# Reordering of the TensorE opening of the input-projection phase: warm-up matmuls, token-block transposes and the first small-projection accumulations

A Trainium2 kernel in Tile, reviewed for correctness before it was run.

## The reference

~~~python
import math
import jax, jax.numpy as jnp
from jax import lax
import numpy as np
D_MODEL = 1024
BATCH = 1
SEQ = 512
DEPTH = 1
N_META = 16
BLOCK_Q = 128
RMS_EPS = 1e-6
MLA_HEADS = 16
MLA_Q_RANK = 256
MLA_KV_RANK = 128
MLA_NOPE_DIM = 64
MLA_ROPE_DIM = 32
MLA_V_DIM = 64
MLA_WIDTH = MLA_HEADS * MLA_V_DIM
MLA_SCALE = 1.0 / math.sqrt(MLA_NOPE_DIM + MLA_ROPE_DIM)
ROPE_THETA = 10000.0
FOX_HEADS = 16
FOX_HEAD_DIM = 64
FOX_WIDTH = FOX_HEADS * FOX_HEAD_DIM
FOX_SCALE = 1.0 / math.sqrt(FOX_HEAD_DIM)
IN_SPLITS = (MLA_Q_RANK, MLA_KV_RANK, MLA_ROPE_DIM, MLA_WIDTH,
             FOX_WIDTH, FOX_WIDTH, FOX_WIDTH, FOX_HEADS, FOX_WIDTH,
             D_MODEL, D_MODEL)
IN_WIDTH = sum(IN_SPLITS)
kernel_name = 'hybrid_mla_fox_gated_merge'
def rmsnorm(x, g):
    xf = x.astype(jnp.float32)
    y = xf * lax.rsqrt(jnp.mean(xf * xf, axis=-1, keepdims=True) + RMS_EPS)
    return (y * g.astype(jnp.float32)).astype(x.dtype)
def rope(x, pos):
    half = x.shape[-1] // 2
    inv_freq = ROPE_THETA ** (-jnp.arange(half, dtype=jnp.float32) / half)
    ang = pos.astype(jnp.float32)[:, None] * inv_freq[None, :]
    cos, sin = jnp.cos(ang), jnp.sin(ang)
    x1 = x[..., :half].astype(jnp.float32)
    x2 = x[..., half:].astype(jnp.float32)
    return jnp.concatenate([x1 * cos - x2 * sin, x1 * sin + x2 * cos], axis=-1).astype(x.dtype)
def causal_block_attention(q, k, v, scale, cum=None):
    B, H, L, _ = q.shape
    n_real = L - N_META
    nb = n_real // BLOCK_Q
    key_pos = jnp.arange(L)
    def attend(qb, qpos, cq=None):
        s = jnp.einsum('bhqd,bhkd->bhqk', qb, k, preferred_element_type=jnp.float32) * scale
        if cq is not None:
            s = s + (cq[..., :, None] - cum[:, :, None, :])
        s = jnp.where(key_pos[None, :] <= qpos[:, None], s, -jnp.inf)
        p = jax.nn.softmax(s, axis=-1)
        return jnp.einsum('bhqk,bhkd->bhqd', p.astype(v.dtype), v)
    out_meta = attend(q[:, :, :N_META], key_pos[:N_META],
                      None if cum is None else cum[:, :, :N_META])
    def to_blocks(a):
        a = a[:, :, N_META:]
        a = a.reshape((B, H, nb, BLOCK_Q) + a.shape[3:])
        return jnp.moveaxis(a, 2, 0)
    xs = (to_blocks(q), key_pos[N_META:].reshape(nb, BLOCK_Q))
    if cum is not None:
        xs = xs + (to_blocks(cum),)
    out_real = lax.map(lambda args: attend(*args), xs)
    out_real = jnp.moveaxis(out_real, 0, 2).reshape(B, H, n_real, v.shape[-1])
    return jnp.concatenate([out_meta, out_real], axis=2)
def setup_inputs(seed: int = 0) -> dict:
    key = jax.random.key(seed)
    ks = jax.random.split(key, 13)
    f32 = jnp.float32
    def gain(k, n):
        return 1.0 + 0.1 * jax.random.normal(k, (DEPTH, n), f32)
    def dense(k, fan_in, fan_out):
        return jax.random.normal(k, (DEPTH, fan_in, fan_out), f32) * fan_in ** -0.5
    return {
        'x': jax.random.normal(ks[0], (BATCH, SEQ, D_MODEL), f32),
        'meta_tokens': jax.random.normal(ks[1], (N_META, D_MODEL), f32),
        'pre_norm_g': gain(ks[2], D_MODEL),
        'w_in': dense(ks[3], D_MODEL, IN_WIDTH),
        'fox_forget_b': jax.random.uniform(ks[4], (DEPTH, FOX_HEADS), f32, 1.0, 4.0),
        'mla_q_norm_g': gain(ks[5], MLA_Q_RANK),
        'mla_kv_norm_g': gain(ks[6], MLA_KV_RANK),
        'w_uq': dense(ks[7], MLA_Q_RANK, MLA_HEADS * (MLA_NOPE_DIM + MLA_ROPE_DIM)),
        'w_ukv': dense(ks[8], MLA_KV_RANK, MLA_HEADS * (MLA_NOPE_DIM + MLA_V_DIM)),
        'w_br_mla': dense(ks[9], MLA_WIDTH, D_MODEL),
        'w_br_fox': dense(ks[10], FOX_WIDTH, D_MODEL),
        'w_out': dense(ks[11], D_MODEL, D_MODEL),
        'post_norm_g': gain(ks[12], D_MODEL),
    }
def reference(x, meta_tokens, pre_norm_g, w_in, fox_forget_b, mla_q_norm_g, mla_kv_norm_g,
              w_uq, w_ukv, w_br_mla, w_br_fox, w_out, post_norm_g):
    B, S, D = x.shape
    L = S + N_META
    pos = jnp.arange(L)
    h = jnp.concatenate([jnp.broadcast_to(meta_tokens[None].astype(x.dtype), (B, N_META, D)), x], axis=1)
    split_idx = np.cumsum(IN_SPLITS)[:-1].tolist()
    def fox_heads(t):
        return t.reshape(B, L, FOX_HEADS, FOX_HEAD_DIM).transpose(0, 2, 1, 3)
    for l in range(DEPTH):
        u = rmsnorm(h, pre_norm_g[l])
        proj = u @ w_in[l]
        (cq, ckv, k_pe_raw, z_mla, fq, fk, fv, f_logit, z_fox, gate_a, gate_b) = jnp.split(proj, split_idx, axis=-1)
        q = (rmsnorm(cq, mla_q_norm_g[l]) @ w_uq[l]).reshape(B, L, MLA_HEADS, MLA_NOPE_DIM + MLA_ROPE_DIM).transpose(0, 2, 1, 3)
        kv = (rmsnorm(ckv, mla_kv_norm_g[l]) @ w_ukv[l]).reshape(B, L, MLA_HEADS, MLA_NOPE_DIM + MLA_V_DIM).transpose(0, 2, 1, 3)
        q_nope, q_pe = q[..., :MLA_NOPE_DIM], q[..., MLA_NOPE_DIM:]
        k_nope, v_mla = kv[..., :MLA_NOPE_DIM], kv[..., MLA_NOPE_DIM:]
        k_pe = rope(k_pe_raw, pos)[:, None]
        q_m = jnp.concatenate([q_nope, rope(q_pe, pos)], axis=-1)
        k_m = jnp.concatenate([k_nope, jnp.broadcast_to(k_pe, (B, MLA_HEADS, L, MLA_ROPE_DIM))], axis=-1)
        o_mla = causal_block_attention(q_m, k_m, v_mla, MLA_SCALE)
        o_mla = o_mla.transpose(0, 2, 1, 3).reshape(B, L, MLA_WIDTH)
        y_mla = (o_mla * jax.nn.silu(z_mla)) @ w_br_mla[l]
        log_f = jax.nn.log_sigmoid((f_logit + fox_forget_b[l]).astype(jnp.float32)).transpose(0, 2, 1)
        cum = jnp.cumsum(log_f, axis=-1)
        o_fox = causal_block_attention(fox_heads(fq), fox_heads(fk), fox_heads(fv), FOX_SCALE, cum)
        o_fox = o_fox.transpose(0, 2, 1, 3).reshape(B, L, FOX_WIDTH)
        y_fox = (o_fox * jax.nn.silu(z_fox)) @ w_br_fox[l]
        mixed = (jax.nn.sigmoid(gate_a) * y_mla + jax.nn.sigmoid(gate_b) * y_fox) @ w_out[l]
        h = h + rmsnorm(mixed, post_norm_g[l])
    return h[:, N_META:]
_drawn_inputs = setup_inputs
def setup_inputs(seed=0):
    import zlib
    import numpy as np
    out = dict(_drawn_inputs(seed))
    spreads = {}
    factors = {}
    for name, (base, spread) in spreads.items():
        noise = np.random.default_rng([zlib.crc32(name.encode()), seed]).standard_normal(out[name].shape)
        drawn = base * np.exp(spread * noise) if base else spread * noise
        out[name] = __import__('jax').numpy.asarray(drawn.astype(out[name].dtype))
    for name, factor in factors.items():
        out[name] = (out[name] * factor).astype(out[name].dtype)
    return out
~~~

## The kernel before

This version passed the check below.

Parts that the change does not touch are left out, as marked.

~~~python
import math
from contextlib import ExitStack, nullcontext
import numpy as np
import concourse.bass as bass
import concourse.tile as tile
from concourse import mybir
from concourse.masks import make_identity
from concourse._compat import with_exitstack
F32 = mybir.dt.float32
F32R = mybir.dt.float32r
F16 = mybir.dt.float16
BF16 = mybir.dt.bfloat16
I32 = mybir.dt.int32
AF = mybir.ActivationFunctionType
ALU = mybir.AluOpType
AX = mybir.AxisListType
PSUM = bass.MemoryType.PSUM
DRAM = bass.MemoryType.DRAM
D = 1024
S = 512
META = 16
L = S + META
NH = 16
KD = D // 128
EPS = 1e-6
R_Q = 256
R_KV = 128
NOPE = 64
ROPE = 32
HD = 64
THETA = 10000.0
O_CQ, O_ZM, O_FQ, O_FK, O_FV, O_F, O_ZF, O_GA, O_GB = 0, 416, 1440, 2464, 3488, 4512, 4528, 5552, 6576
NSM = R_Q + R_KV + ROPE + NH
SC_MLA = 1.0 / math.sqrt(NOPE + ROPE)
SC_FOX = 1.0 / math.sqrt(HD)
NEG = -1.0e30
PSCALE = 512.0
GRP = ((0, 1, 2), (3,))
SF_STEP = 272
PN_STEP = 5
HALF = 272
ROW = 64
# ... lines 43 to 45 left out
def block_kernel(ctx: ExitStack, tc: tile.TileContext, x, meta_tokens, pre_norm_g, w_in, fox_forget_b,
# ... lines 47 to 56 left out
    const = ctx.enter_context(tc.tile_pool(name="const", bufs=1))
    dram = ctx.enter_context(tc.tile_pool(name="dram", bufs=1, space=DRAM))
    ident = const.tile([128, 128], F32, tag="ident", name="ident")
    make_identity(nc, ident)
    eps_t = const.tile([128, 32], F32, tag="eps", name="eps_t")
    nc.gpsimd.memset(eps_t[:, 0:1], EPS)
    nc.gpsimd.memset(eps_t[:, 1:2], 4.0 * EPS)
    uT0 = [const.tile([128, KD, ROW + L - META], F32R, tag=n, name=n) for n in ("uTh", "uTl")]
    uTh, uTl = (t[:, :, ROW - META :] for t in uT0)
    padp = ctx.enter_context(tc.tile_pool(name="padp", bufs=1, side="right"))
    pad = padp.tile([128, 56], F32, tag="pad", name="pad")
    c_dram = dram.tile([2, NH, L], F32, tag="cdram", name="c_dram")
    qpe_dram = dram.tile([NH, 2, 2, 16, S], F32, tag="qpedram", name="qpe_dram")
    wp = ctx.enter_context(tc.tile_pool(name="wp", bufs=3))
# ... lines 71 to 85 left out
    def wload(srcs):
        uid[0] += 1
        u = uid[0]
        raw = wp.tile([128, 1024], F32, tag="wraw", name=f"wraw{u}")
# ... lines 90 to 102 left out
    def wsplit(ld):
        u, raw, parts, n = ld
        wh, wl = (wp.tile([128, 1024], F32R, tag=t, name=f"{t}{u}") for t in ("wh", "wl"))
# ... lines 106 to 130 left out
    thp = ctx.enter_context(tc.tile_pool(name="thp", bufs=5, side="right"))
    cctx = ExitStack()
    cqk = cctx.enter_context(tc.tile_pool(name="cqk", bufs=1))
    cTh = cqk.tile([128, 3, L], F32R, tag="cTh", name="cTh")
    cTl = cqk.tile([128, 3, L], F32R, tag="cTl", name="cTl")
    accp = ctx.enter_context(tc.tile_pool(name="accp", bufs=3, space=PSUM))
    def acc(name):
        return accp.tile([128, 512], F32, tag="acc", name=name)
# ... lines 139 to 167 left out
    REAL = [slice(META, L)]
    ALLT = [slice(0, HALF), slice(HALF, L)]
# ... lines 170 to 181 left out
    hlp = fctx.enter_context(tc.tile_pool(name="hlp", bufs=2))
    fx = fctx.enter_context(tc.tile_pool(name="fx", bufs=1))
    CT = fx.tile([128, L], F32R, tag="CT", name="CT")
    ONE = fx.tile([128, 128], F32R, tag="ONE", name="ONE")
    KP = [fx.tile([128, L], F32R, tag=n, name=n) for n in ("KPH", "KPL")]
    nc.vector.memset(f32(CT), 0.0)
    nc.vector.memset(f32(ONE), 0.0)
    for h in range(2):
        nc.vector.memset(f32(ONE[64 * h : 64 * h + 2, :]), 1.0)
    hls = {}
    def hl_done(key, n, w):
        def done(i, ps):
            if i == 0:
                hls[key] = hlp.tile([128, 2, n], F32R, tag=f"hl{key[0]}", name="hl" + "".join(map(str, key)))
            hl = hls[key]
            o = w * i
            w_ = min(w, n - o)
            with tc.high_priority(offset=30):
                halved[key, i] = nc.scalar.copy(hl[:, 0, o : o + w_], ps).ins
                lowered[key, i] = split_lo(nc.vector, hl[:, 1, o : o + w_], ps, hl[:, 0, o : o + w_]).ins
        return done
    def q_fox(pr):
        return unit(f"fq{pr}", win_w(O_FQ, pr), u_act, KD, REAL, hl_done(("q", 1, pr), S, S))
    def k_fox(pr):
        halves = hl_done(("k", 1, pr), L, HALF)
        def done(i, ps):
            halves(i, ps)
            if pr and i:
                for h in range(2):
                    with tc.issue_after(first_t[0]) if pr == 1 else nullcontext():
                        dma(f32(CT[64 * h : 64 * h + 2, :]), c_dram[:, 2 * pr + h, :])
        return unit(f"fk{pr}", win_w(O_FK, pr), u_act, KD, ALLT, done)
    lctx = ExitStack()
    with ExitStack() as ph:
        pa = ph.enter_context(tc.tile_pool(name="pa", bufs=2))
        pa1 = ph.enter_context(tc.tile_pool(name="pa1", bufs=1))
        pal = lctx.enter_context(tc.tile_pool(name="pal", bufs=1, side="right"))
        ppt = ph.enter_context(tc.tile_pool(name="ppt", bufs=2, space=PSUM))
        pps = ph.enter_context(tc.tile_pool(name="pps", bufs=2, space=PSUM, side="right"))
        warm = pa1.tile([1, 16], F32, tag="warm", name="warm")
        pin = tc.keep_in_program_order
        hts = {}
        halves = (slice(0, 512), slice(512, D))
        def load_h(t):
            pool, tag = (wp, "wraw") if t < 3 else (pa, "ht")
            hts[t] = pool.tile([128, D], F32, tag=tag, name=f"ht{t}")
            if t == 0:
                nc.sync.dma_start(hts[t][:, halves[0]], x2[0:128, halves[0]])
                pin(nc.scalar.dma_start(hts[t][:, halves[1]], x2[0:128, halves[1]]))
            elif t < 4:
                nc.sync.dma_start(hts[t], x2[128 * t : 128 * t + 128])
            else:
                nc.sync.dma_start(hts[t][0:META], meta_tokens)
        load_h(0)
        pin(nc.scalar.activation(warm[:, 0:1], eps_t[0:1, 0:1], AF.Sqrt))
        wf = pa1.tile([128, KD, NH], F32, tag="wf", name="wf")
        nc.gpsimd.dma_start(wf, win[:, :, O_F : O_F + NH])
        nc.gpsimd.memset(f32(KP[1]), 0.0)
        g8 = pa1.tile([KD, 128], F32, tag="g8", name="g8")
        nc.sync.dma_start(g8, pre_norm_g[0].rearrange("(k p) -> k p", p=128))
        gcol = pa1.tile([128, KD], F32, tag="gcol", name="gcol")
        load_h(1)
        wsh = pa1.tile([128, KD, NSM], F32R, tag="wsh", name="wsh")
        wsl = pa1.tile([128, KD, NSM], F32R, tag="wsl", name="wsl")
        wsr = []
        nsm0 = NSM - NH
        for c in range(4):
            r = pa.tile([128, 2, nsm0], F32, tag="wsr", name=f"wsr{c}", bufs=4)
            nc.sync.dma_start(r, win[:, 2 * c : 2 * c + 2, 0:nsm0])
            wsr.append(r)
        def small_hi(c, copy):
            return copy(wsh[:, 2 * c : 2 * c + 2, 0:nsm0], wsr[c])
        def small_lo(c, eng):
            cs = slice(2 * c, 2 * c + 2)
            return eng.tensor_tensor(out=wsl[:, cs, 0:nsm0], in0=wsr[c], in1=f32(wsh[:, cs, 0:nsm0]), op=ALU.subtract)
        for t in (2, 4, 3):
            load_h(t)
        gq = pa1.tile([128, R_Q + R_KV], F32, tag="gq", name="gq")
        nc.sync.dma_start(gq[:, 0:R_Q], mla_q_norm_g[0:1].broadcast_to([128, R_Q]))
        nc.sync.dma_start(gq[:, R_Q:], mla_kv_norm_g[0:1].broadcast_to([128, R_KV]))
        rt = pa1.tile([128, 5, 4, 16], F32, tag="rt", name="rt")
        nc.sync.dma_start(rt, rope_tok)
        fb = pa1.tile([NH, 1], F32, tag="fb", name="fb")
        nc.sync.dma_start(fb, fox_forget_b.rearrange("a h -> h a"))
        fa = pal.tile([NH, 3, L], F32, tag="fa", name="fa")
        nc.gpsimd.memset(fa[:, 2], 0.0)
        fT = pal.tile([NH, L], F32, tag="fT", name="fT")
        def rstd(dst, ss, n, epsc, rows, pin=lambda ins: ins):
            pin(nc.scalar.activation(dst, ss, AF.Sqrt, bias=eps_t[:rows, epsc : epsc + 1], scale=1.0 / n))
            pin(nc.vector.reciprocal(dst, dst))
        hns, sts, pts0, squared = {}, {}, {}, {}
        def squares(t, pin):
            rows = 128 if t < 4 else META
            ht = hts[t]
            hn = hns[t] = pa.tile([128, D], F32, tag="hn", name=f"hn{t}", bufs=3)
            st1 = sts[t] = pa.tile([128, 16], F32, tag="st1", name=f"st1_{t}")
            if t == 0:
                pin(nc.scalar.activation(hn[:, halves[0]], ht[:, halves[0]], AF.Square, accum_out=st1[:, 2:3]))
                pin(nc.vector.tensor_tensor_reduce(out=hn[:, halves[1]], in0=ht[:, halves[1]], in1=ht[:, halves[1]], scale=1.0,
                                                   scalar=0.0, op0=ALU.mult, op1=ALU.add, accum_out=st1[:, 3:4]))
                pin(nc.vector.tensor_scalar(out=st1[:, 0:1], in0=st1[:, 2:3], scalar1=1.0 / D, scalar2=EPS, op0=ALU.mult,
                                            op1=ALU.add))
                pin(nc.scalar.activation(st1[:, 1:2], st1[:, 3:4], AF.Sqrt, bias=st1[:, 0:1], scale=1.0 / D))
                pin(nc.vector.reciprocal(st1[:, 1:2], st1[:, 1:2]))
            else:
                pin(nc.scalar.activation(hn[:rows], ht[:rows], AF.Square, accum_out=st1[:rows, 0:1]))
                rstd(st1[:rows, 1:2], st1[:rows, 0:1], D, 0, rows, pin)
        def scaled(t, pin):
            rows = 128 if t < 4 else META
            for sl in halves if t == 0 else [slice(0, D)]:
                pin(nc.vector.tensor_scalar(out=hns[t][:rows, sl], in0=hts[t][:rows, sl], scalar1=sts[t][:rows, 1:2],
                                            scalar2=None, op0=ALU.mult))
        def turn(t):
            rows = 128 if t < 4 else META
            for half in range(2):
                pt = acc(f"pt{t}_{half}").rearrange("p (a b) -> p a b", a=4) if t in (1, 4) else \
                    ppt.tile([128, 4, 128], F32, tag="pt", name=f"pt{t}_{half}")
                pts0[t, half] = pt
                for kk in range(4):
                    k = 4 * half + kk
                    tps(pt[:, kk, :rows], hns[t][:rows, 128 * k : 128 * k + 128], ident[:rows, :rows])
        def turned(t, lo, ks, pin):
            rows, d0 = (128, META + 128 * t) if t < 4 else (META, 0)
            for k in ks:
                src = pts0[t, k // 4][:, k % 4, :rows]
                hi, gk = uTh[:, k, d0 : d0 + rows], gcol[:, k : k + 1]
                if lo:
                    pin(nc.vector.scalar_tensor_tensor(out=uTl[:, k, d0 : d0 + rows], in0=src, scalar=gk, in1=f32(hi),
                                                       op0=ALU.mult, op1=ALU.subtract))
                else:
                    pin(nc.scalar.activation(hi, src, AF.Copy, scale=gk))
        def turned_all(t):
            rows, d0 = (128, META + 128 * t) if t < 4 else (META, 0)
            for half in range(2):
                um = pa.tile([128, 4, 16], F32, tag="um", name=f"um{t}_{half}")
                ks, ts = slice(4 * half, 4 * half + 4), slice(d0, d0 + rows)
                nc.vector.tensor_tensor(out=um, in0=pts0[t, half][:, :, :rows], op=ALU.mult,
                                        in1=gcol[:, ks].unsqueeze(2).broadcast_to([128, 4, rows]))
                nc.scalar.copy(uTh[:, ks, ts], um)
                split_lo(nc.vector, uTl[:, ks, ts], um, uTh[:, ks, ts])
        psms = {}
        def small(t, which, ks=range(KD)):
            d0, q0 = (META + 128 * t, 0) if t < 4 else (0, R_Q)
            if t not in psms:
                psms[t] = acc("psm4")[:, 0:NSM] if t == 4 else pps.tile([128, NSM], F32, tag="psm", name=f"psm{t}")
            ts = slice(d0, d0 + 128)
            for k in ks:
                for q, (u, w) in enumerate(((uTh, wsh), (uTl, wsh), (uTh, wsl))):
                    if q in which:
                        mm(psms[t][:, q0:], u[:, k, ts], w[:, k, q0:], start=(k == 0 and q == 0),
                           stop=(k == KD - 1 and q == 2))
        def back(t):
            rows, d0, q0 = (128, META + 128 * t, 0) if t < 4 else (META, 0, R_Q)
            psm = psms[t]
            sm = pa.tile([128, NSM], F32, tag="sm", name=f"sm{t}")
            st2 = pa.tile([128, 16], F32, tag="st2", name=f"st2_{t}")
            k0 = R_Q + R_KV
            both = [(a, b, i) for a, b, i in ((0, R_Q, 0), (R_Q, k0, 1)) if a >= q0]
            for a, b, i in both:
                squared[t] = nc.scalar.activation(sm[:rows, a:b], psm[:rows, a:b], AF.Square, scale=(b - a) ** -0.5,
                                                  accum_out=st2[:rows, i : i + 1]).ins
            tm = pa.tile([128, 2, 2, 16], F32, tag="tm", name=f"tm{t}")
            for i in range(2):
                for cs in range(2):
                    nc.vector.tensor_tensor(out=tm[:rows, i, cs], in0=psm[:rows, k0 + 16 * i : k0 + 16 * i + 16],
                                            in1=rt[:rows, t, 2 * i + cs], op=ALU.mult)
            nc.vector.tensor_tensor(out=sm[:rows, k0 : k0 + 32].rearrange("p (a b) -> p a b", a=2), in0=tm[:rows, 0],
                                    in1=tm[:rows, 1], op=ALU.add)
            rstd(st2[:rows, 2 + both[0][2] : 4], st2[:rows, both[0][2] : 2], 1, 0, rows)
            nc.scalar.copy(sm[:rows, k0 + 32 :], psm[:rows, k0 + 32 :])
            for a, b, i in both:
                nc.vector.scalar_tensor_tensor(out=sm[:rows, a:b], in0=psm[:rows, a:b], scalar=st2[:rows, 2 + i : 3 + i],
                                               in1=gq[:rows, a:b], op0=ALU.mult, op1=ALU.mult)
            return sm
        def latent(t, sm):
            rows, d0, q0 = (128, META + 128 * t, 0) if t < 4 else (META, 0, R_Q)
            k0 = R_Q + R_KV
            pc = pps.tile([128, 4, 128], F32, tag="pc", name=f"pc{t}", bufs=1)
            i0 = q0 // 128
            for i in range(i0, 3):
                tps(pc[:, i, :rows], sm[:rows, 128 * i : 128 * i + 128], ident[:rows, :rows])
            tps(pc[0 : ROPE + NH, 3, :rows], sm[:rows, k0:NSM], ident[:rows, :rows])
            ds = slice(d0, d0 + rows)
            with tc.high_priority(offset=60):
                nc.scalar.copy(cTh[:, i0:3, ds], pc[:, i0:3, :rows])
                nc.scalar.copy(KP[0][0:ROPE, ds], pc[0:ROPE, 3, :rows])
                nc.scalar.activation(fT[:, ds], pc[ROPE : ROPE + NH, 3, :rows], AF.Identity, bias=fb)
                split_lo(nc.vector, cTl[:, i0:3, ds], pc[:, i0:3, :rows], cTh[:, i0:3, ds])
                split_lo(nc.vector, KP[1][0:ROPE, ds], pc[0:ROPE, 3, :rows], KP[0][0:ROPE, ds])
        order = tc.manual_schedule(engines={mybir.EngineType.PE})
        ph.enter_context(order)
        free = lambda ins: ins
        spun = acc("spun")
        for _ in range(8):
            mm(spun, ONE, CT[:, 0:512], start=True, stop=True)
        gps = ppt.tile([128, 4, 128], F32, tag="pt", name="gps")
        tps(gps[:, 0, 0:KD], g8, ident[0:KD, 0:KD])
        squares(0, pin)
        scaled(0, pin)
        pin(nc.vector.tensor_copy(gcol, gps[:, 0, 0:KD]))
        turn(0)
        for _ in range(4):
            mm(spun, ONE, CT[:, 0:512], start=True, stop=True)
        squares(1, pin)
        scaled(1, pin)
        pin(nc.gpsimd.tensor_copy(wsh[:, :, nsm0:], wf))
        for c in range(4):
            pin(small_hi(c, nc.gpsimd.tensor_copy))
        turn(1)
        turned(0, 0, range(KD), pin)
        turned(0, 1, range(KD), pin)
        pin(nc.gpsimd.tensor_tensor(out=wsl[:, :, nsm0:], in0=wf, in1=f32(wsh[:, :, nsm0:]), op=ALU.subtract))
        for c in (0, 1):
            pin(small_lo(c, nc.gpsimd))
        turned(1, 0, range(KD), pin)
        turned(1, 1, range(KD), pin)
        small(0, (0, 1))
        small(1, (0, 1))
        for c in (2, 3):
            pin(small_lo(c, nc.vector))
        squares(2, pin)
        scaled(2, pin)
        squares(4, pin)
        scaled(4, pin)
        squares(3, pin)
        scaled(3, pin)
        small(0, (2,))
        sms = {0: back(0)}
        turn(2)
        turn(4)
        small(1, (2,))
        turned_all(4)
        turned(2, 0, range(KD), free)
        turned(2, 1, range(KD), free)
        sms[1] = back(1)
        three, first_half, second_half = (0, 1, 2), range(KD // 2), range(KD // 2, KD)
        small(4, three)
        sms[4] = back(4)
        latent(0, sms[0])
        turn(3)
        turned(3, 0, range(KD), free)
        turned(3, 1, range(KD), free)
        small(2, three, first_half)
        latent(1, sms[1])
        small(2, three, second_half)
        sms[2] = back(2)
        small(3, three, first_half)
        latent(4, sms[4])
        small(3, three, second_half)
        sms[3] = back(3)
        latent(2, sms[2])
        qk = q_fox(0) + k_fox(0)
        behind[:] = [squared[1]]
        run(qk[:7])
        latent(3, sms[3])
        nc.scalar.activation(fa[:, 0], fT, AF.Abs)
        nc.scalar.activation(fa[:, 0], fa[:, 0], AF.Exp, scale=-1.0)
        nc.scalar.activation(fa[:, 0], fa[:, 0], AF.Ln, bias=1.0)
        nc.vector.scalar_tensor_tensor(out=fa[:, 1], in0=fT, scalar=0.0, in1=fa[:, 0], op0=ALU.min, op1=ALU.subtract)
        run(qk[7:])
        with tc.issue_after(lowered[("k", 1, 0), 1]):
            nc.vector.tensor_tensor_scan(out=fa[:, 0], data0=fa[:, 1], data1=fa[:, 2], initial=0.0, op0=ALU.add,
                                         op1=ALU.add)
        ch = pal.tile([NH, 2, L], F32R, tag="ch", name="ch")
        with tc.issue_after(halved[("k", 1, 0), 1]):
            nc.scalar.activation(ch[:, 0], fa[:, 0], AF.Copy, scale=-1.0 / SC_FOX)
            nc.scalar.activation(pad[0:1, 0:1], eps_t[0:1, 0:1], AF.Exp)
        nc.vector.scalar_tensor_tensor(out=ch[:, 1], in0=fa[:, 0], scalar=-1.0 / SC_FOX, in1=f32(ch[:, 0]),
                                       op0=ALU.mult, op1=ALU.subtract)
        for i in range(2):
            for h in range(2):
                nc.sync.dma_start(f32(CT[64 * h + i : 64 * h + i + 1, :]), f32(ch[h : h + 1, i]))
        for i in range(2):
            sums_out.append(nc.sync.dma_start(c_dram[i], f32(ch[:, i])).ins)
    gctx = ctx.enter_context(ExitStack())
    PAIRED = [i + 4 * j for i in range(4) for j in range(2)]
    gates = [(i, 1) for i in range(KD)] + [(i, 0) for i in PAIRED]
    def gate_unit():
        i, br = gates.pop(0)
        def done(_, ps):
            ths[i, br] = thp.tile([128, S], F32, tag="th", name=f"th{i}{br}")
            nc.scalar.activation(ths[i, br], ps, AF.Tanh, scale=0.5)
        return unit(f"pg{i}{br}", win_w((O_GA, O_GB)[br], i), u_act, KD, REAL, done)
    with ExitStack() as att:
        att.enter_context(tc.manual_schedule(engines={mybir.EngineType.PE}))
        ac = att.enter_context(tc.tile_pool(name="ac", bufs=1))
        aw = att.enter_context(tc.tile_pool(name="aw", bufs=2))
        stp = att.enter_context(tc.tile_pool(name="stp", bufs=4, space=PSUM))
        ovp = att.enter_context(tc.tile_pool(name="ovp", bufs=1, space=PSUM))
        QP = ac.tile([128, S], F32R, tag="QP", name="QP")
        maskt = ac.tile([128, L + 16], BF16, tag="maskt", name="maskt")
        nc.gpsimd.memset(maskt, 0.0)
        nc.gpsimd.affine_select(out=maskt[:, 400:L], in_=maskt[:, 400:L], pattern=[[-1, 128]], base=0,
                                channel_multiplier=1, compare_op=ALU.is_ge, fill=NEG)
        pn = [ac.tile([128, 2, n, 128], F16, tag=f"pn{g}", name=f"pn{g}") for g, n in enumerate((17, 9))]
        pts = [ac.tile([128, 9, 512], F16, tag=f"pt{h}", name=f"pt{h}") for h in range(2)]
        vh = ac.tile([128, 9, 128], F16, tag="vh", name="vh")
        vps = [ac.tile([128, 9, 128], F16, tag=f"vp{s}", name=f"vp{s}") for s in range(2)]
        nc.gpsimd.memset(vh[:, 0], 0.0)
        for b in range(4):
            nc.gpsimd.memset(pn[b // 3][:, :, PN_STEP * b % 15, :], 0.0)
        gT = []
        wuqh = wuq.rearrange("p k (h e) -> p k h e", e=NOPE + ROPE)
        def load_qp(pr):
            dma(f32(QP), qpe_dram[2 * pr : 2 * pr + 2].rearrange("h i x f s -> (h i x f) s"))
        def q_mla(pr):
            ld = []
            def load():
                if not ld:
                    ld.append(wload([wuq[:, :, 192 * pr : 192 * pr + 192], wukv[:, 256 * pr : 256 * pr + 256]]))
            def get():
                load()
                u, raw, _, _ = ld[0]
                wh, wl = (wp.tile([128, 1024], F32R, tag=t, name=f"{t}{u}") for t in ("wh", "wl"))
                cuts = [(raw[:, 0:384].rearrange("p (b e) -> p b e", e=96)[:, :, 0:NOPE], lambda t: t[:, 0:256].rearrange("p (b e) -> p b e", e=NOPE)),
                        (raw[:, 384:640].rearrange("p (h a e) -> p a h e", h=2, a=2), lambda t: t[:, 256:512].rearrange("p (a h e) -> p a h e", a=2, h=2))]
                for src, to in cuts:
                    with tc.issue_after(behind[0]) if behind else nullcontext():
                        nc.scalar.copy(to(wh), src)
                for src, to in cuts:
                    split_lo(nc.gpsimd, to(wl), src, to(wh))
                w = mw[pr] = [(wh[:, o : o + 128], wl[:, o : o + 128]) for o in range(0, 512, 128)]
                return (lambda k: w[k][0]), (lambda k: w[k][1])
            get.load = load
            halves = hl_done(("q", 0, pr), S, S)
            def q_done(i, ps):
                halves(i, ps)
                if pr:
                    load_qp(pr)
            return unit(f"mq{pr}", get, cq_act, 2, REAL, q_done)
        def pe_unit(g):
            def room():
                if g == 0:
                    return [p.rearrange("p a b -> p (a b)")[:, 0 : 8 * S].bitcast(F32).rearrange("p (c s) -> p c s", c=4)
                            for p in pts]
                return gT[0][:, 4:8], gT[1][:, 4:8]
            def results(x):
                if g == 0:
                    return gT[x][:, 4:6]
                return room()[x][:, 2:4]
            if g == 0:
                nc.sync.dma_start(room()[0][:, 0:2], rope_pe)
            out = []
            w = {}
            def half(xi, ws=None):
                if ws:
                    w[0] = ws
                return (lambda k: w[0][2 * xi + k][0]), (lambda k: w[0][2 * xi + k][1])
            def srcs():
                if g:
                    tc.keep_in_program_order(nc.sync.dma_start(room()[0][:, 0:2], rope_pe))
                return [wuqh[:, k, 8 * g : 8 * g + 8, NOPE + 16 * x : NOPE + 16 * x + 16]
                        for x in range(2) for k in range(2)]
            for xi in range(2):
                get = (lambda: half(1)) if xi else weights(srcs, lambda ws: half(0, ws))
                def done(i, ps, xi=xi):
                    r0, tt = room()
                    for cs in range(2):
                        nc.vector.tensor_tensor(out=tt[:, 2 * xi + cs], in0=ps, in1=r0[:, cs], op=ALU.mult)
                out += unit(f"ppe{g}{xi}", get, cq_act, 2, REAL, done)
            def rest(x):
                tt, rr = room()[1], results(x)
                nc.gpsimd.tensor_tensor(out=tt[:, x], in0=tt[:, x], in1=tt[:, 3 - x], op=(ALU.subtract, ALU.add)[x])
                hi, lo = rr[:, 0], rr[:, 1]
                nc.gpsimd.tensor_copy(hi.bitcast(F32R), tt[:, x])
                split_lo(nc.gpsimd, lo.bitcast(F32R), tt[:, x], hi)
                if g:
                    store(x, 0, 8)
                else:
                    for h in range(2):
                        for i in range(2):
                            r = 64 * h + 32 * i + 16 * x
                            dma(f32(QP[r : r + 16]), rr[16 * h : 16 * h + 16, i])
            def store(x, a, b):
                for i in range(2):
                    dma(qpe_dram[8 * g + a : 8 * g + b, i, x], results(x)[16 * a : 16 * b, i])
            return out, rest, store
        mw = {}
        def k_mla(pr):
            return unit(f"mk{pr}", lambda: by_k(mw[pr][2], 1), ckv_act, 1, ALLT, hl_done(("k", 0, pr), L, HALF))
        vsc = {}
        def v_unit(br, pr):
            st = {}
            if br == 0:
                get = lambda: by_k(mw[pr][3], 1)
                nk, act = 1, ckv_act
            else:
                get, nk, act = win_w(O_FV, pr), KD, u_act
            def done(i, ps):
                if i == 0:
                    st["sc"] = aw.tile([128, 16], F32, tag="vsc", name=f"vsc{br}{pr}", bufs=4)
                    st["ps"] = ps
                sc = st["sc"]
                nc.vector.tensor_reduce(out=sc[:, i : i + 1], in_=ps, op=ALU.max, axis=AX.X, apply_absolute_value=True)
                if i == 0:
                    return
                nc.vector.tensor_scalar(out=sc[:, 2:3], in0=sc[:, 0:1], scalar1=sc[:, 1:2], scalar2=None, op0=ALU.max)
                nc.vector.tensor_single_scalar(out=sc[:, 2:3].bitcast(I32), in_=sc[:, 2:3].bitcast(I32),
                                               scalar=0x7F800000, op=ALU.bitwise_and)
                nc.vector.tensor_scalar(out=sc[:, 2:3], in0=sc[:, 2:3], scalar1=2.0 ** -100, scalar2=2.0 ** -14,
                                        op0=ALU.max, op1=ALU.mult)
                nc.vector.reciprocal(sc[:, 3:4], sc[:, 2:3])
                nc.gpsimd.tensor_scalar(out=sc[:, 4:5], in0=sc[:, 2:3], scalar1=0.5 / PSCALE, scalar2=None, op0=ALU.mult)
                lead = st["ps"][:, 0:META]
                nc.scalar.activation(vh[:, 0, 0:64].rearrange("p (r c) -> p r c", c=32)[:, :, 0:META],
                                     lead.unsqueeze(1).broadcast_to([128, 2, META]), AF.Copy, scale=sc[:, 3:4])
                parts = [(vh[:, 0, 64 : 64 + META], lead, vh[:, 0, 0:META])]
                for q, p in enumerate((st["ps"][:, META:], ps)):
                    p = p.rearrange("p (j c) -> p j c", c=128)
                    hi, lo = (vh[:, 4 * q + 1 : 4 * q + 5].rearrange("p (j l) c -> p j l c", l=2)[:, :, l] for l in range(2))
                    nc.scalar.activation(hi, p, AF.Copy, scale=sc[:, 3:4])
                    parts.append((lo, p, hi))
                for lo, p, hi in parts:
                    nc.vector.scalar_tensor_tensor(out=lo, in0=p, scalar=sc[:, 3:4], in1=hi, op0=ALU.mult, op1=ALU.subtract)
                vsc[br, pr] = sc[:, 4:5]
            def tr():
                dma(vps[br], vh.rearrange("p t c -> p (t c)"), nc.sync.dma_start_transpose)
            return unit(f"v{br}{pr}", get, act, nk, ALLT, done), [(0, tr)]
        sils = {}
        def z_unit(br, pr):
            def done(i, pz):
                sil = aw.tile([128, S], F32, tag="sil", name=f"sil{br}{pr}")
# ... lines 604 to 610 left out
        def attention(br, pr):
# ... lines 612 to 626 left out
            def scores(g):
                banks = (((0, 0, 144, 0), (1, 0, 272, 144)), ((2, 0, 400, 0),)) if g == 0 else \
                    (((3, 0, HALF, 0),), ((3, HALF, L - HALF, 0),))
                def fn():
                    if g == 0:
                        for t in ("nb", "su", "ri"):
                            sums[t] = aw.tile([128, 2, 4], F32, tag=t, name=f"{t}{nm_}")
                    sfs[g] = aw.tile([128, 2, (2 * SF_STEP + 400, L)[g]], F32, tag=f"sf{g}", name=f"sf{nm_}{g}", bufs=1)
                    for ib, parts in enumerate(banks):
                        ps = [stp.tile([128, 512], F32, tag="st", name=f"st{nm_}{g}{ib}{h}") for h in range(2)]
# ... lines 637 to 656 left out
            def norm(g):
                def fn():
# ... lines 659 to 662 left out
                    mt = aw.tile([128, 2, nb_, META], F32, tag=f"mt{g}", name=f"mt{nm_}{g}", bufs=1)
# ... lines 664 to 688 left out
            def values():
                po = ovp.tile([128, 512], F32, tag="ov", name=f"ov{nm_}")
# ... lines 691 to 745 left out
        gpool = gctx.enter_context(tc.tile_pool(name="gpool", bufs=1, side="right"))
        gT += [gpool.tile([128, KD, S], F32, tag=n, name=n) for n in ("gT0", "gT1")]
# ... lines 748 to 803 left out
    with ExitStack() as mg:
        mg.enter_context(tc.manual_schedule(engines={mybir.EngineType.PE}))
        m1 = mg.enter_context(tc.tile_pool(name="m1", bufs=1, side="right"))
        mgg = ExitStack()
        m2 = mgg.enter_context(tc.tile_pool(name="m2", bufs=1))
        HK = KD // 2
        gh, gl = (m2.tile([128, KD, S], F32R, tag=n, name=n) for n in ("gh", "gl"))
        tb = [m1.tile([128, HK, 512], F32, tag=f"tb{n}", name=f"tb{n}") for n in range(4)]
        a1 = [m1.tile([128, HK, 256], F32R, tag=n, name=n) for n in ("a1h", "a1l")]
        a2 = [m1.tile([128, HK, S], F32R, tag=n, name=n) for n in ("a2h", "a2l")]
# ... lines 814 to 873 left out
        o1 = mg.enter_context(tc.tile_pool(name="o1", bufs=1))
        op5 = mg.enter_context(tc.tile_pool(name="op5", bufs=5, space=PSUM))
        yo, xr = (o1.tile([128, 4, D], F32, tag=n, name=n) for n in ("yo", "xr"))
        gp = o1.tile([128, D], F32, tag="gp", name="gp")
        ss = pad[:, 16:32].rearrange("p (t n) -> p t n", t=4)
        jk = op5.tile([128, 512], F32, tag="po", name="jk")
# ... lines 880 to 918 left out
        X, Z = ([op5.tile([128, 512], F32, tag="po", name=f"{n}{r}") for r in range(2)] for n in "xz")
        Y = [acc(f"y{r}") for r in range(2)]
# ... lines 921 to 963 left out
_INS = ['x', 'meta_tokens', 'pre_norm_g', 'w_in', 'fox_forget_b', 'mla_q_norm_g', 'mla_kv_norm_g', 'w_uq', 'w_ukv',
        'w_br_mla', 'w_br_fox', 'w_out', 'post_norm_g']
_OUTS = [((1, S, D), 'float32')]
def _rope_tables():
# ... lines 968 to 976 left out
    pe = np.stack([np.tile(cos[META:].T, (8, 1)), np.tile(sin[META:].T, (8, 1))], axis=1)
    return {'rope_tok': tok, 'rope_pe': np.ascontiguousarray(pe)}
def kernel(**inputs):
# ... lines 980 to 986 left out
    for name in _INS + ['rope_tok', 'rope_pe']:
        a = np.ascontiguousarray(inputs[name] if name in inputs else tables[name])
        arrays[f"in_{name}_dram"] = a
        args.append(nc.dram_tensor(f"in_{name}_dram", a.shape, _mybir.dt.from_np(a.dtype), kind="ExternalInput").ap())
    for i, (shape, dtype) in enumerate(_OUTS):
        dt = _mybir.dt.from_np(np.dtype(dtype))
        args.append(nc.dram_tensor(f"out_{i}_dram", shape, dt, kind="ExternalOutput").ap())
# ... lines 994 to 998 left out
~~~

## The change

The opening of the projection phase runs TensorE in a hand-written order. This version issues the first two K-tiles of token block 0's small projection as soon as that block's transposed activations are split into high and low parts, and only then transposes block 1. One warm-up matmul is dropped, because the early projection matmuls now occupy TensorE during that stretch. The rest of block 0's high-weight products follow after the block 1 transposes, in the same accumulation group.

~~~diff
--- before.py
+++ after.py
@@ -379,24 +379,25 @@
         squares(0, pin)
         scaled(0, pin)
         pin(nc.vector.tensor_copy(gcol, gps[:, 0, 0:KD]))
         turn(0)
-        for _ in range(4):
+        for _ in range(3):
             mm(spun, ONE, CT[:, 0:512], start=True, stop=True)
         squares(1, pin)
         scaled(1, pin)
         pin(nc.gpsimd.tensor_copy(wsh[:, :, nsm0:], wf))
         for c in range(4):
             pin(small_hi(c, nc.gpsimd.tensor_copy))
-        turn(1)
         turned(0, 0, range(KD), pin)
         turned(0, 1, range(KD), pin)
+        small(0, (0, 1), range(2))
+        turn(1)
         pin(nc.gpsimd.tensor_tensor(out=wsl[:, :, nsm0:], in0=wf, in1=f32(wsh[:, :, nsm0:]), op=ALU.subtract))
         for c in (0, 1):
             pin(small_lo(c, nc.gpsimd))
         turned(1, 0, range(KD), pin)
         turned(1, 1, range(KD), pin)
-        small(0, (0, 1))
+        small(0, (0, 1), range(2, KD))
         small(1, (0, 1))
         for c in (2, 3):
             pin(small_lo(c, nc.vector))
         squares(2, pin)
~~~

## The check

The check is the build for the chip, then a run in the instruction-level simulator with its race detector on. The run must end, and the outputs must be finite and agree with the reference within bounds. The ways it can end:

A. it passes
B. a data race: two accesses to the same memory (SBUF, PSUM or DRAM) that nothing orders, a PSUM bank conflict among them
C. a semaphore race: a wait that different increments can meet, or an increment or clear that is not ordered with a wait and can change what the wait sees
D. deadlock or hang: instructions wait on each other for ever, whether the build finds the cycle, the simulator stops, or the run times out
E. NaN or inf turns up in an output or on the way
F. wrong values: finite, but they differ from the reference by more than the check allows
G. a read of memory that was never written or still holds another tile's data, or an access out of bounds
H. the build refuses the kernel: no space, an operand or instruction that the hardware rules do not allow, or a check of the builder such as low-precision accumulation
I. the chip stops the program with an error

## The review, before the run

The edit moves `turn(1)`, cuts `small(0, (0, 1))` into `range(2)` and `range(2, KD)`, and shortens a warm-up loop. TensorE is under `manual_schedule`, so its order is the text order. The main risk is therefore a wait on work that itself sits behind TensorE.

**Deadlock.** The new TensorE order is `turn(0)`, three `spun` matmuls, `small(0)` for k=0,1, `turn(1)`, `small(0)` for k=2..7, `small(1)`.
- The early matmuls need `uTh`/`uTl` k=0,1 from `turned(0, …)` and `wsh` rows 0 and 1.
- `turned(0, …)` reads only `pts0[0, …]` and `gcol`. On ScalarE and VectorE it is pinned behind `squares(1)` and `scaled(1)`, which need `ht1` and no output of `turn(1)`.
- The `wsh` rows come from `pin(small_hi(c, nc.gpsimd.tensor_copy))` and the `wf` copy. Those wait only for DMAs.
- The `wsr` tag has `bufs=4` for four loads, so no load waits for a slot.
- `turned(1, …)` still follows `turn(1)` in the text, and nothing that the early matmuls need follows `turned(1, …)`. There is no cycle.

**PSUM slots.** The pools use 3 (`acc`) + 2 (`pt`) + 2 (`psm`) + 1 (`pc`) = 8 banks.
- `gps`, `pt0_0` and `pt0_1` share two `pt` slots. `pt0_1` waits for the `gcol` copy, as before.
- `acc` is taken by `spun`, `pt1_0`, `pt1_1`, then `pt4_0`, `pt4_1`, `psm4`. This order is unchanged.
- `psm0` is now first written before `pt1_0`, but in another pool. Within `psm` the order is still 0, 1, 2, 3.

**SBUF slots.** `hn` has three buffers.
- `hn4` needs `hn0` released by `turn(0)`, and `hn3` needs `hn1` released by `turn(1)`.
- Both transposes still precede `turn(2)`, the first TensorE work after `squares(3)`.
- `st1` has two buffers. `st1_2` needs the end of `scaled(0)`, which is far earlier.

**Accumulation in `psm0`.**
- `start=(k == 0 and q == 0)` fires once, in the first half. `stop` fires once, at k=7, q=2, in the later `small(0, (2,))`.
- `psms` stores the tile, so the second call does not allocate again: `if t not in psms`.
- Between the halves, `turn(1)` writes only `acc` banks. The Trainium skill's PSUM page limits the clearing by a starting matmul or transpose to the bank it writes, so `psm0` keeps its written bits.
- The old code already does this with `small(2, three, first_half)`, `latent(1, …)`, `small(2, three, second_half)`.

**Unwritten reads.**
- The early half uses q in (0, 1), which is (`uTh`, `wsh`) and (`uTl`, `wsh`). `wsl`, written later, is not touched.
- Columns 16:144 of `uTh` and `uTl` are exactly what `turned(0)` writes: `d0 = META`, 128 rows.
- All 432 columns of `wsh` are covered: 0:416 by `small_hi`, 416:432 by the `wf` copy. Both precede the matmuls in the text, so Tile sees the dependencies.
- `turned(0)` moving ahead in effect is harmless: `pts0[0, …]` was filled by `turn(0)`.

**Races and semaphores.** No explicit semaphore is added. Every new cross-engine edge is an ordinary tile dependency. The relative pinned order on ScalarE, VectorE and GpSimd is unchanged, because only TensorE calls moved across the pinned calls.

**Warm-up.** `spun` is never read. Its operands `ONE` and `CT` are set by memset before the phase, and dropping one matmul changes no value.

**Numerics.** For `psm0` the sequence (k, q) = (0,0), (0,1), (1,0), … (7,1), then q=2, is identical to before. Results should be bit-identical.

**Least trusted place.** The early `small(0, (0, 1), range(2))` stalls TensorE on GpSimd's weight copies, ahead of `turn(1)`. If the first `wsr` load depended on block 1's transposes, this would hang. It does not: `load_h(1)` and the `wsr` loads go into fresh slots. The cost can only be time.

Chances: A 95%, B 1%, C 0.5%, D 1.5%, E 0.3%, F 0.6%, G 0.4%, H 0.6%, I 0.1%.
Forecast: A.

## The result

The version passed the check. It also gave the right result on a Trainium2 chip.

## An earlier try

An earlier version of this change read memory that it had not written, or went out of bounds:

~~~text
RuntimeError: Attempt to read data for sbuf tensor uTh_68 (id: 8) accessed memory that's uninitialized
~~~

From that version to this one:

~~~diff
--- before.py
+++ after.py
@@ -376,27 +376,27 @@
             mm(spun, ONE, CT[:, 0:512], start=True, stop=True)
         gps = ppt.tile([128, 4, 128], F32, tag="pt", name="gps")
         tps(gps[:, 0, 0:KD], g8, ident[0:KD, 0:KD])
         squares(0, pin)
         scaled(0, pin)
         pin(nc.vector.tensor_copy(gcol, gps[:, 0, 0:KD]))
         turn(0)
         for _ in range(3):
             mm(spun, ONE, CT[:, 0:512], start=True, stop=True)
-        small(0, (0, 1), range(2))
         squares(1, pin)
         scaled(1, pin)
         pin(nc.gpsimd.tensor_copy(wsh[:, :, nsm0:], wf))
         for c in range(4):
             pin(small_hi(c, nc.gpsimd.tensor_copy))
-        turn(1)
         turned(0, 0, range(KD), pin)
         turned(0, 1, range(KD), pin)
+        small(0, (0, 1), range(2))
+        turn(1)
         pin(nc.gpsimd.tensor_tensor(out=wsl[:, :, nsm0:], in0=wf, in1=f32(wsh[:, :, nsm0:]), op=ALU.subtract))
         for c in (0, 1):
             pin(small_lo(c, nc.gpsimd))
         turned(1, 0, range(KD), pin)
         turned(1, 1, range(KD), pin)
         small(0, (0, 1), range(2, KD))
         small(1, (0, 1))
         for c in (2, 3):
             pin(small_lo(c, nc.vector))
~~~

## Which parts matter

Each of these was run through the same check:

- the change without its part at lines 383 to 383 (from `for _ in range(4):`) of the kernel before: passed the check

## Why

The change passes because the early projection matmuls stand, in the text, after every write they read. An earlier try that did not do this failed.

**Unwritten reads, which the earlier try decides.** `small(0, (0, 1), range(2))` reads `uTh`, `uTl` and `wsh` for k=0 and 1. In the passing version it follows `pin(small_hi(c, nc.gpsimd.tensor_copy))`, the `wf` copy and both `turned(0, …)` calls. Tile derives dependencies from the accesses already traced, so these writes become the producers that the matmuls wait for.

In the earlier try the same call stood directly after the three `spun` matmuls. There `turned(0, …)` and the `wsh` copies came later in the text. In the code shown, no producer of the `uTh` columns it reads had been traced, so the matmul had no such write to wait for. The simulator stopped with "Attempt to read data for sbuf tensor uTh_68 (id: 8) accessed memory that's uninitialized". By the text `wsh` was unwritten at that point too, but the message names only `uTh`. From that version to this one, that call moved below `turned(0, …)` and `turn(1)` moved below it; nothing else differs.

**Deadlock.** TensorE follows text order. `turn(0)` and the `spun` loop come first, then `small(0, …, range(2))`, then `turn(1)`.
- The early matmuls wait for `turned(0, …)`, which reads `pts0[0, …]` and `gcol`. Both come from TensorE work earlier in the order.
- `squares(1)` and `scaled(1)`, pinned before `turned(0, …)`, need `ht1` and not `pt1`.
- The GpSimd copies need only loads. The `wsr` tiles have `bufs=4` for four loads.

None of these waits points forward to `turn(1)` or past it. By reading, moving the early call above `turn(0)` with `turned(0, …)` left below would fail as the earlier try did (not run). Moving `turned(1, …)` above `turn(1)` would fail sooner, at the lookup `pts0[t, k // 4]`, while the kernel is being traced (not run).

**The accumulation in two pieces.** `psms` keeps `psm0` between the calls, through `if t not in psms`. `start=(k == 0 and q == 0)` is true once, and `stop` is true once, at k=7 in the later `small(0, (2,))`. Between the pieces `turn(1)` writes its tiles from `acc`, in other banks. The Trainium skill's "PSUM — Partial Sum Buffer" limits the clearing by a starting write to its own bank and the quadrants it covers. Had `turn(1)` written into the bank of `psm0`, the sum could have been lost (not run). The order of the (k, q) terms in `psm0` is the same as before.

**Slots.** `spun`, `pt1_0` and `pt1_1` take the three `acc` slots as before. `psm0` is still the first `psm` tile. The moved TensorE calls leave the pinned order on the other engines as it was.

**The warm-up loop.** The kernel with four matmuls kept and everything else changed also passed. So the shorter loop is not needed for the pass, and the reordering passed the check with either count. `spun` is not read in the code shown.

**Not settled.** No timing is shown. Whether TensorE loses time waiting for `wsh` before `turn(1)`, or gains by starting the projection early, is open. The absence of a cycle rests on reading and on the passing builds and runs shown.

## On a chip

A simulator pass alone leaves open how a chip behaves, but here a Trainium2 run also gave the right result. Speed stays open: the Trainium skill's "TensorE: Matmul & The Clock Gate" says the array clock follows a free-running activity window, so the effect of one warm-up matmul fewer cannot be read from either result.

## The review in hindsight

The forecast was right, and the deciding step is under "Unwritten reads": "Both precede the matmuls in the text, so Tile sees the dependencies". That sentence speaks of `wsh`; for `uTh` and `uTl` the review has "are exactly what `turned(0)` writes", and its TensorE order rests on those writes. The earlier try confirms that this is the point on which the change turns, since it failed on `uTh` when the same call stood above the writes of `uTh` and `wsh`.

The review gave its least trust to a TensorE stall and a possible hang. The earlier try shows that the nearer danger was the position of the call relative to `turned(0, …)`; the review checked the columns that `turned(0)` writes and gave that ending 0.4%, which the result does not contradict.

Two statements are wrong without consequence. The review says that `turned(0, …)` reads only `pts0[0, …]` and `gcol`, but its low pass also reads `uTh`, which its high pass has just written; this adds no wait on TensorE. The review also calls `turn(2)` "the first TensorE work after `squares(3)`", but `small(0, (2,))` stands between them. The slot argument survives, because the `hn` tiles in question are released by `turn(0)` and `turn(1)`, which both come earlier in the order.

## What to carry to other kernels

When a matmul is moved earlier in a Tile kernel, list each operand range it reads and find its write above the new line. A producer further down the text is not waited for, and the read meets unwritten memory, as the earlier try did, or whatever older data stands there. When an accumulation is split around other TensorE work, check that the start flag fires once, on the first matmul, and that no starting matmul or transpose in between writes the same PSUM bank and quadrants.
